# A change to a kernel

A Trainium2 kernel in raw Bass. Each change is traced through the code before it is run; then its result is given, and at the end why.

## The inputs

From the reference program:

~~~python
D_MODEL = 1024
BATCH = 1
SEQ = 512
DEPTH = 1
HEAD_DIM = 64
HEADS_PER_GROUP = 4
DILATION_GROUPS = ((128, 1), (512, 4), (2048, 16))
N_GROUPS = len(DILATION_GROUPS)
N_ATTN_HEADS = N_GROUPS * HEADS_PER_GROUP
ATTN_WIDTH = N_ATTN_HEADS * HEAD_DIM
ATTN_OUT_WIDTH = HEADS_PER_GROUP * HEAD_DIM
QUERY_BLOCK = 128
CONV_WIDTH = D_MODEL // 2
CONV_KERNEL = 31
N_BRANCHES = 2
SPLIT_POINTS = (ATTN_WIDTH, 2 * ATTN_WIDTH, 3 * ATTN_WIDTH, 3 * ATTN_WIDTH + 2 * CONV_WIDTH)
IN_COLS = 3 * ATTN_WIDTH + 2 * CONV_WIDTH + N_BRANCHES * D_MODEL
N_BUCKETS = 32
MAX_DISTANCE = 2048
N_EXPERTS = 16
N_EXPERT_GROUPS = 4
EXPERTS_PER_GROUP = N_EXPERTS // N_EXPERT_GROUPS
TOP_K = 2
D_FF_EXPERT = D_MODEL
MOE_BLOCK = 128
ALPHA = (2 * DEPTH) ** 0.25
BETA = (8 * DEPTH) ** -0.25
LN_EPS = 1e-5
kernel_name = "hybrid_dilated_attn_conformer_grouped_moe_deepnorm"
_drawn_inputs = setup_inputs
def setup_inputs(seed: int = 0) -> dict:
    key = jax.random.key(seed)
    ks = jax.random.split(key, 18)
    f32 = jnp.float32
    def nrm(k, shape, fan_in, scale=1.0):
        return jax.random.normal(k, shape, f32) * (scale * fan_in ** -0.5)
    def gain(k, shape):
        return 1.0 + 0.02 * jax.random.normal(k, shape, f32)
    def small(k, shape):
        return 0.02 * jax.random.normal(k, shape, f32)
    x = jax.random.normal(ks[0], (BATCH, SEQ, D_MODEL), f32)
    w_in = nrm(ks[1], (DEPTH, D_MODEL, IN_COLS), D_MODEL)
    w_in = w_in.at[..., 2 * ATTN_WIDTH:3 * ATTN_WIDTH].multiply(BETA)
    return {
        "x": x,
        "w_in": w_in,
        "w_attn_out": nrm(ks[2], (DEPTH, ATTN_OUT_WIDTH, D_MODEL), ATTN_OUT_WIDTH),
        "w_conv_out": nrm(ks[3], (DEPTH, CONV_WIDTH, D_MODEL), CONV_WIDTH),
        "w_o": nrm(ks[4], (DEPTH, D_MODEL, D_MODEL), D_MODEL, BETA),
        "conv_w": nrm(ks[5], (DEPTH, CONV_KERNEL, CONV_WIDTH), CONV_KERNEL),
        "conv_b": small(ks[6], (DEPTH, CONV_WIDTH)),
        "conv_ln_g": gain(ks[7], (DEPTH, CONV_WIDTH)),
        "conv_ln_b": small(ks[8], (DEPTH, CONV_WIDTH)),
        "ln_mix_g": gain(ks[9], (DEPTH, D_MODEL)),
        "ln_mix_b": small(ks[10], (DEPTH, D_MODEL)),
        "expert_w_gate_up": nrm(ks[11], (DEPTH, N_EXPERTS, D_MODEL, 2 * D_FF_EXPERT), D_MODEL, BETA),
        "expert_w_down": nrm(ks[12], (DEPTH, N_EXPERTS, D_FF_EXPERT, D_MODEL), D_FF_EXPERT, BETA),
        "ln_ffn_g": gain(ks[13], (DEPTH, D_MODEL)),
        "ln_ffn_b": small(ks[14], (DEPTH, D_MODEL)),
        "router_w": nrm(ks[15], (D_MODEL, N_EXPERTS), D_MODEL),
        "rel_bias": 0.5 * jax.random.normal(ks[16], (N_BUCKETS, N_ATTN_HEADS), f32),
    }
def setup_inputs(seed=0):
    import zlib
    import numpy as np
    out = dict(_drawn_inputs(seed))
    spreads = {}
    factors = {'conv_b': 6.404,
     'conv_ln_g': 25.363,
     'conv_ln_b': 64.631,
     'ln_ffn_g': 20.876,
     'ln_ffn_b': 21.752,
     'rel_bias': 20.761,
     'ln_mix_b': 2.702,
     'w_attn_out': 3.86}
    for name, (base, spread) in spreads.items():
        noise = np.random.default_rng([zlib.crc32(name.encode()), seed]).standard_normal(out[name].shape)
        drawn = base * np.exp(spread * noise) if base else spread * noise
        out[name] = __import__('jax').numpy.asarray(drawn.astype(out[name].dtype))
    for name, factor in factors.items():
        out[name] = (out[name] * factor).astype(out[name].dtype)
    return out
~~~

## The kernel

This version passes the check below. Parts that the changes do not touch are left out, as marked.

~~~python
from contextlib import ExitStack
import math
import numpy as np
import concourse.bass as bass
from concourse import mybir
F32 = mybir.dt.float32
F32R = mybir.dt.float32r
I32 = mybir.dt.int32
ALU = mybir.AluOpType
ACT = mybir.ActivationFunctionType
AX = mybir.AxisListType
P = 128
D = 1024
S = 512
NT = S // P
KT = D // P
HD = 64
# ... lines 18 to 20 left out
GW = HPG * HD
# ... lines 22 to 27 left out
NE = 16
# ... lines 29 to 34 left out
CH = 2048
CC = CH // KT
RM, HM = 3, 2
RE = 16
GU, DN = 8, 4
TAB = 32
MAXOV = TAB - 1 - NE
HALF = P // 2
STRIP = 32
STACK = 32 + HPG
FRONT = KT // 2
SHARE = (2, 3, 1, 1, 1, 4, 2, 6, 1, 3, 3, 3, 3, 3, 2, 2)
WIDE = 7
BY_PLACE = (0, 1, WIDE, 5, 9, 10, 11, 12, 13, 6, 14, 15, 2, 3, 4, 8)
FIXED = NE - 1
SECOND = TAB - 1
SKIP = 8 * S
STEPS = [(i, half) for i in range(FIXED) for half in ((None,) if SHARE[i] <= 3 else (0, 1))]
EXTRA = len(STEPS) - FIXED
# ... lines 54 to 60 left out
    i, half = STEPS[j]
# ... lines 62 to 66 left out
def downs(half):
    return DN if half is None else DN // 2
def chunk_places():
    gate, down, at = [], [], 0
    for j, (i, half) in enumerate(STEPS):
# ... lines 72 to 77 left out
GATE_AT, DOWN_AT, STATIC = chunk_places()
SPLIT = {GATE_AT[j] + c for j, (_, half) in enumerate(STEPS) if half is not None for c in range(gates(half))}
LATE = STATIC - 12 * FIXED
# ... lines 81 to 83 left out
    for half in range(2):
# ... lines 85 to 94 left out
NM = len(CHUNKS)
# ... lines 96 to 120 left out
    plan, at = {}, 0
# ... lines 122 to 133 left out
def build(nc, x, w_in, w_attn_out, w_conv_out, w_o, conv_w, conv_b, conv_ln_g, conv_ln_b,
# ... lines 135 to 137 left out
    with ctx:
        base = (nc.sbuf_base + 63) // 64 * 64
        KB = 1024
        def at(name, shape, dt, kb):
            return nc.alloc_sbuf_tensor_at(name, shape, dt, offset=base + int(kb * KB)).ap()
        def sem(name):
            return ctx.enter_context(nc.semaphore(name))
# ... lines 145 to 151 left out
        x1 = at("x1", [P, NT, D], F32, 88)
# ... lines 153 to 162 left out
        xt = at("xt", [P, NT, D], F32, 144)
# ... lines 164 to 171 left out
        lnm = at("lnm", [P, 2, D], F32, 116)
        csil = at("csil", [P, 2, S], F32, 128)
        RAW_KB = (184.5, 160, 168.5, 176.5, 152, 40, 48, 32, 56, 72, 64, 80, 0, 8, 16, 24)
        raw_e = [at(f"raw_e{s}", [P, CH], F32, RAW_KB[s]) for s in range(RE)]
        xe = [at(f"xe{s}", [P, D], F32, (104, 108)[s]) for s in range(2)]
        xe2 = at("xe2", [HALF, D], F32, 112)
        ye2 = at("ye2", [HALF, D], F32, 112)
        ye = [at(f"ye{s}", [P, D], F32, (116, 120)[s]) for s in range(2)]
        pe_sel = at("pe_sel", [P, 2, NT, P], F32, 128)
        wide = at("wide", [P, TAB, NE], F32, 132)
# ... lines 182 to 188 stand in the diff
        lnf = at("lnf", [P, 2, D], F32, RAW_KB[6])
        small = [194.5]
        def tiny(name, shape, dt=F32):
            n = int(np.prod(shape[1:])) * 4
            t = at(name, shape, dt, small[0])
            small[0] += (n + 31) // 32 * 32 / KB
            return t
        ident = tiny("ident", [P, P])
# ... lines 197 to 202 left out
        cst = tiny("cst", [P, 112])
# ... lines 204 to 207 left out
        stats = tiny("stats", [P, NT, 2, 6])
        mv = tiny("mv", [P, NT, 2])
# ... lines 210 to 224 left out
        gwt = tiny("gwt", [P, 2, NT])
# ... lines 226 to 231 left out
        warm = tiny("warm", [P, 1])
# ... lines 233 to 236 left out
        rows = tiny("rows", [P, NT, 2, 2], I32)
# ... lines 238 to 251 left out
        ps = ctx.enter_context(nc.psum_tensor("ps", [P, 8, S], F32)).ap()
# ... lines 253 to 257 left out
        raw_in_m = [sem(f"raw_in_m{s}") for s in range(RM)]
        SHARED = {5: 1, 6: 2, 7: 0}
        raw_in = [raw_in_m[SHARED[s]] if s in SHARED else sem(f"raw_in{s}") for s in range(RE)]
        M_USES = [len(range(SHARED[s], NM, RM)) if s in SHARED else 0 for s in range(RE)]
        front_in, front_hi, front_lo = sem("front_in"), sem("front_hi"), sem("front_lo")
        hi_ready, lo_ready = sem("hi_ready"), sem("lo_ready")
        chunk_used = sem("chunk_used")
        token_in = [sem(f"token_in{t}") for t in range(NT)]
        sq_in, tab_in, cw_in, ln_in, small_in = (sem(n) for n in
                                                       ("sq_in", "tab_in", "cw_in", "ln_in", "small_in"))
        cleared = sem("cleared")
        cw_T, cw_ready = sem("cw_T"), sem("cw_ready")
        xT_done, xh_ready, xl_ready = sem("xT_done"), sem("xh_ready"), sem("xl_ready")
        gt_mm, gt_sb, grow_out, gt_out, bm_in = (sem(n) for n in ("gt_mm", "gt_sb", "grow_out", "gt_out", "bm_in"))
        mix_split = sem("mix_split")
        proj_done, proj_evac, pair_used = sem("proj_done"), sem("proj_evac"), sem("pair_used")
        glu_sig, glu_done = sem("glu_sig"), sem("glu_done")
        conv_op = sem("conv_op")
        att_s, s_add, s_max, att_exp, r_den, att_p = (sem(n) for n in
                                                      ("att_s", "s_add", "s_max", "att_exp", "r_den", "att_p"))
        att_t, pt_evac, att_o, o_evac = sem("att_t"), sem("pt_evac"), sem("att_o"), sem("o_evac")
        ln_den, lse_ready, lse_T, mixv, mix_exp, mix_F, mixc, aT_sum, aT_hi, aT_ready = (
            sem(n) for n in ("ln_den", "lse_ready", "lse_T", "mixv", "mix_exp", "mix_F", "mixc", "aT_sum", "aT_hi",
                             "aT_ready"))
        cT_done, cstat, cnorm, cb_T, c_silu, c_hi, c_ready = (
            sem(n) for n in ("cT_done", "cstat", "cnorm", "cb_T", "c_silu", "c_hi", "c_ready"))
        sig1, sig0 = sem("sig1"), sem("sig0")
        mcv, mga, merged_sum, m_hi, m_ready = (sem(n) for n in ("mcv", "mga", "merged_sum", "m_hi", "m_ready"))
        xr_in, wo_done, wo_used, lnv, x1_ready = (
            sem(n) for n in ("xr_in", "wo_done", "wo_used", "lnv", "x1_ready"))
        x1_T, x1T_sb, logits, rv, r_exp, sel_ready, rank_mm, tables = (
            sem(n) for n in ("x1_T", "x1T_sb", "logits", "rv", "r_exp", "sel_ready", "rank_mm", "tables"))
        newton, residual = sem("newton"), sem("residual")
# ... lines 291 to 297 stand in the diff
        xe_late, second, xe_T, xt_ready = (sem(n) for n in ("xe_late", "second", "xe_T", "xt_ready"))
        silu_done, he_ready, he_T, hT_ready = (sem(n) for n in ("silu_done", "he_ready", "he_T", "hT_ready"))
        yc_ready, ye_ready, y_late, ye_free = (sem(n) for n in ("yc_ready", "ye_ready", "y_late", "ye_free"))
        y_out = [sem(f"y_out{s}") for s in range(2)]
# ... lines 302 to 309 stand in the diff
        wao_v = w_attn_out.rearrange("a (k p) c -> p (a k) c", p=P)
        wo_v = w_o.rearrange("a (k p) c -> p (a k) c", p=P)
        wgu_v = expert_w_gate_up.rearrange("a e (k p) c -> (a e) k p c", p=P)
        wgh_v = expert_w_gate_up.rearrange("a e (j k p) (t h c) -> (a e) h j p k t c", p=P, k=2, t=2, h=2)
        wdn_v = expert_w_down.rearrange("a e (c k p) n -> (a e) c p k n", p=P, k=2)
        x_v = x.rearrange("b (t p) d -> p (b t) d", p=P)
        out_v = out.rearrange("b (t p) d -> (b t) p d", p=P)
# ... lines 317 to 331 left out
            k = {"in": KT, "vpair": 4, "conv": CT, "attn": 2, "o": 2}[kind]
            return tile.rearrange("p (k c) -> p k c", k=k)
        def rows_of(i):
            n = slots_of(i)
            flat = xt_strip[i % 2] if isinstance(i, int) else xt_strip[1]
            return flat[:, 0:KT * n].rearrange("p (k c) -> p k c", c=n)
# ... lines 338 to 343 stand in the diff
        @block.sync
        def _(sp):
            def fetch(slot, src):
                dst = raw_e[slot]
                if len(src.shape) == 3:
                    dst = dst.rearrange("p (k c) -> p k c", k=2)
                sp.dma_start(dst, src).then_inc(raw_in[slot], 16)
            def fetch_half(slot, src):
                dst = raw_e[slot].rearrange("p (k t c) -> p k t c", k=2, t=2)
                for k in range(2):
                    sp.dma_start(dst[:, k], src[:, k]).then_inc(raw_in[slot], 16)
            def gate_source(e, half, c):
                if isinstance(e, int):
                    return wgu_v[e, c] if half is None else wgh_v[e, half, c]
                if half is None:
                    return wgu_v[bass.ds(e, 1)].rearrange("a c p n -> (a c) p n")[c]
                return wgh_v[bass.ds(e, 1)].rearrange("a h j p k t c -> (a h) j p k t c")[half][c]
            def down_source(e, c):
                return wdn_v[e, c] if isinstance(e, int) else wdn_v[bass.ds(e, 1)].rearrange(
                    "a c p k n -> (a c) p k n")[c]
            def load(p, src):
                sp.wait_ge(chunk_used, p - RE + 1)
                if p in SPLIT:
                    fetch_half(p % RE, src)
                else:
                    fetch(p % RE, src)
            def load_late(p, slot, src):
                sp.wait_ge(chunk_used, p - 11)
                fetch(slot, src)
            sp.dma_start(ident, c_square[0]).then_inc(sq_in, 16)
            for t in range(NT):
                sp.dma_start(xt[:, t], x_v[:, t]).then_inc(token_in[t], 16)
            for n in range(NM):
# ... lines 377 to 388 left out
                dst, src = in_tiles(raw_m[n % RM], n), mixer_source(n)
                if n == 0:
                    sp.dma_start(dst[:, 0:FRONT], src[:, 0:FRONT]).then_inc(front_in, 16)
                    dst, src = dst[:, FRONT:], src[:, FRONT:]
                sp.dma_start(dst, src).then_inc(raw_in_m[n % RM], 16)
# ... lines 394 to 409 left out
            for j in range(2, len(STEPS)):
# ... lines 411 to 415 left out
                before, part = STEPS[j - 1]
                for c in range(downs(part)):
                    load(DOWN_AT[j - 1] + c, down_source(ids[before], DN // 2 * (part or 0) + c))
            nblk = sp.value_load(eti[0:1, TAB:TAB + 1], min_val=0, max_val=MAXOV) + NE
# ... lines 420 to 446 left out
        def _(pool):
# ... lines 448 to 471 left out
            pool.dma_start(cst, c_square[3, :, 0:112]).then_inc(small_in, 16)
# ... lines 473 to 476 left out
            pool.dma_start(x1, x_v).then_inc(xr_in, 16)
            for j, v in enumerate((ln_mix_g, ln_mix_b)):
                pool.dma_start(lnm[:, j], bass.AP(v.tensor, 0, [[0, P], [1, D]])).then_inc(ln_in, 16)
# ... lines 480 to 484 left out
            for t in range(NT):
                pool.wait_ge(ln1_scaled, t + 1)
                pool.dma_start(x1n_v[t], x1[:, t]).then_inc(x1n_out, 16)
# ... lines 488 to 500 left out
            def scatter(i):
                n = min(slots_of(i), P)
                pool.wait_ge(ye_ready, i + 1)
# ... lines 504 to 520 left out
            for i in range(1, FIXED - 1):
                gather(i + 2)
                scatter(i - 1)
            scatter(FIXED - 2)
            pool.wait_ge(tables, 1)
            nblk = pool.value_load(eti[0:1, TAB:TAB + 1], min_val=0, max_val=MAXOV) + NE
            pool.wait_ge(y_out[0], FIXED // 2 * 16)
            pool.sem_inc(ye_free, 1)
            def store_last(i, copies):
                pool.tensor_copy(sidx[0:HALF], slots[0:HALF, bass.ds(2 * i + 1, 1)]).then_inc(pidx, 1)
                pool.wait_ge(ye_ready, i + 1)
                pool.sem_inc(steps_begun, 1)
                pool.wait_ge(pidx, copies)
                pool.sem_inc(steps_begun, 1)
                store_rows(sidx[0:HALF], ye[0][0:HALF], y_late)
                pool.wait_ge(y_late, (i - FIXED + 2) * 16)
                pool.sem_inc(ye_free, 1)
            with pool.Fori(FIXED, nblk) as i:
                pool.wait_ge(xe_T, i)
                pool.sem_inc(steps_begun, 1)
                pool.tensor_copy(gidx[0:HALF], slots[0:HALF, bass.ds(2 * i + 2, 1)]).then_inc(pidx, 1)
                pool.wait_ge(pidx, (i - FIXED) * 2 + 1)
                pool.sem_inc(steps_begun, 1)
                fetch_rows(xe[1][0:HALF], gidx[0:HALF], x1n, xe_late)
# ... lines 545 to 559 stand in the diff
                pe.matmul(dst, a1, b1, start=first, stop=False)
                pe.matmul(dst, a2, b2, start=False, stop=False)
            def with_lo(dst, a, b, last):
                return pe.matmul(dst, a, b, start=False, stop=last)
            pe.wait_ge(pool_set, 1)
            for _ in range(9):
                pe.matmul(ps[:, 7, 0:P], ones, ones, start=True, stop=True)
            pe.wait_ge(sq_in, 16)
            for t in range(NT):
                pe.wait_ge(token_in[t], 16)
                for k in range(KT):
                    mm = pe.transpose(ps[:, k, t * P:(t + 1) * P], xt[:, t, k * P:(k + 1) * P], ident)
# ... lines 572 to 574 left out
            for _ in range(8):
                pe.transpose(ps[:, 0, 0:P], xt[:, 0, 0:P], ident)
# ... lines 577 to 641 left out
            for s in range(58):
# ... lines 643 to 696 left out
                n, first, last = chunk_of_step(s)
# ... lines 698 to 725 left out
                if s in (12, 13):
                    g, half = 0, s - 12
                    for q in range(2):
                        i = 2 * half + q
                        dst = ps[:, bank, q * GW:(q + 1) * GW]
# ... lines 731 to 787 left out
            for place, (c, t) in enumerate(order):
# ... lines 789 to 802 left out
                for half in range(2):
                    if c == 0:
                        pe.wait_ge(mga, 2 * t + half + 1)
                    col = slice(half * 512, (half + 1) * 512)
                    for k in range(2):
                        kk = 2 * c + k
# ... lines 809 to 811 left out
                    for k in range(2):
                        kk = 2 * c + k
# ... lines 814 to 830 left out
            for t in range(NT - 1):
                rest = NT - 1 - t
                mm = pe.matmul(ps[:, 1, (t + 1) * NE:NT * NE].rearrange("p (t e) -> p t e", e=NE), ones,
                               sel[:, t].unsqueeze(1).to_broadcast([P, rest, NE]), start=False, stop=(rest == 1),
                               skip_group_check=True)
# ... lines 836 to 856 left out
            def transpose_rows(i, done):
                n = min(slots_of(i), P)
                if not (isinstance(done, int) and done == 0):
                    pe.wait_ge(hT_ready, done)
                if isinstance(i, int):
                    pe.wait_ge(xe_in[i % 2], (i + 1) // 2 * 16)
                else:
                    pe.wait_ge(xe_late, (i - FIXED) * 16)
                    pe.sem_inc(steps_begun, 1)
                src = xe[i % 2] if isinstance(i, int) else xe[1]
                for k in range(KT):
                    mm = pe.transpose(ps[:, 6 + k // 4, k % 4 * n:(k % 4 + 1) * n], src[0:n, k * P:(k + 1) * P],
                                      ident[0:n, 0:n])
                if isinstance(i, int) and i == WIDE:
                    pe.wait_ge(second, 16)
                    for k in range(KT):
                        mm = pe.transpose(ps[:, 5, k * HALF:(k + 1) * HALF], xe2[:, k * P:(k + 1) * P],
                                          ident[0:HALF, 0:HALF])
                mm.then_inc(xe_T, 1)
            def gate_chunk(i, c, w, xt, bank):
                for g in range(strips_of(i)):
                    for s in range(4):
                        at_ = slice(s * STRIP, (s + 1) * STRIP)
                        mm = pe.matmul(ps[at_, bank + g], xt[:, c, g * STRIP:(g + 1) * STRIP],
                                       w[:, s * 512:(s + 1) * 512], start=(c == 0), stop=(c == GU - 1))
                mm.then_inc(chunk_used, 1)
            def half_gate_chunk(i, c, w, xt, bank):
                for k in (2 * c, 2 * c + 1):
                    for g in range(strips_of(i)):
                        for s in range(4):
                            at_ = slice(s * STRIP, (s + 1) * STRIP)
                            col = k % 2 * D + s * 256
                            mm = pe.matmul(ps[at_, bank + g // 2, g % 2 * 256:(g % 2 + 1) * 256],
# ... lines 890 to 913 stand in the diff
            def transpose_hidden(j, rows):
                pe.wait_ge(he_ready, j + 1)
                pe.wait_ge(xt_ready, rows)
                if not isinstance(j, int):
                    pe.sem_inc(steps_begun, 1)
                for g in range(banks_of(j)):
                    for b in range(4):
                        mm = pe.transpose(ps[:, 6 + g // 2, (g % 2 * 4 + b) * HALF:(g % 2 * 4 + b + 1) * HALF],
                                          strip[HALF:P, g, b * P:(b + 1) * P], ident[HALF:P, HALF:P])
                mm.then_inc(he_T, 1)
            def first_block():
# ... lines 925 to 927 left out
                for c in range(GU):
# ... lines 929 to 933 left out
                    gate_chunk(0, c, raw_e[c], rows_of(0), gate_bank(0))
                    if c == GU - 3:
                        pe.wait_ge(row_sb, KT // 2)
                        transpose_rows(1, 0)
            def gate_up(j):
                i, half = STEPS[j]
# ... lines 940 to 942 left out
                for c in range(gates(half)):
                    p = GATE_AT[j] + c
                    pe.wait_ge(raw_in[p % RE], landed(p))
                    if half is None:
                        gate_chunk(i, c, raw_e[p % RE], rows_of(i), gate_bank(j))
                    else:
                        half_gate_chunk(i, c, raw_e[p % RE], rows_of(i), gate_bank(j))
                if half != 0:
                    transpose_rows(i + 1, j)
            def down(j):
                i, half = STEPS[j]
                pe.wait_ge(hT_ready, j + 1)
                if i > 0 and half != 1:
                    pe.wait_ge(ye_ready, i)
                for c in range(downs(half)):
# ... lines 958 to 967 stand in the diff
                for c in range(GU):
# ... lines 969 to 994 stand in the diff
                act.wait_ge(raw_in_m[n % RM], 16 * (n // RM + 1))
                if n == PAIR + HM:
                    act.wait_ge(pair_used, 2)
                elif HM <= n < 24 + HM:
                    act.wait_ge(proj_done, STEP_END[n - HM] + 1)
                elif n >= HM:
                    act.wait_ge(wo_used, n - HM - 23)
                act.activation(hi_m[n % HM], raw_m[n % RM], ACT.Copy).then_inc(hi_ready, 1)
            def deviation(t, wait, n, done):
                act.wait_ge(wait, n)
                act.activation(sd[:, t], mv[:, t, 1:2], ACT.Sqrt, bias=cst[:, 36:37]).then_inc(done, 1)
            act.wait_ge(sq_in, 16)
            cut_at = FRONT * CC
            for k in range(KT):
                act.wait_ge(xT_done, k + 1)
                act.activation(xh[:, k], ps[:, k], ACT.Copy).then_inc(xh_ready, 1)
                if k == 1:
                    act.wait_ge(front_in, 16)
                    act.activation(hi_m[0][:, 0:cut_at], raw_m[0][:, 0:cut_at], ACT.Copy).then_inc(front_hi, 1)
            act.wait_ge(raw_in_m[0], 16)
            act.activation(hi_m[0][:, cut_at:], raw_m[0][:, cut_at:], ACT.Copy).then_inc(hi_ready, 1)
            def evacuate(s):
# ... lines 1017 to 1023 left out
                elif s in (12, 13):
                    act.activation(vv[0][:, 2 * (s - 12):2 * (s - 12) + 2],
                                   ps[:, s % 2].rearrange("p (i c) -> p i c", i=2), ACT.Copy).then_inc(proj_evac, 1)
                elif s in PAIR_STEPS:
                    act.activation(vv[1][:, s - 18], ps[:, s % 2, 0:GW], ACT.Copy)
                    act.activation(vv[2][:, s - 18], ps[:, s % 2, GW:2 * GW], ACT.Copy).then_inc(proj_evac, 1)
                elif s in QKV_STEPS:
# ... lines 1031 to 1034 left out
                    act.activation(qk[:, g % 2, r // 2, r % 2], ps[:, s % 2], ACT.Copy,
                                   scale=HD ** -0.5 if r < 2 else 1.0).then_inc(proj_evac, 1)
                elif s in G1_STEPS:
                    act.activation(sg1[:, s - 26], ps[:, s % 2], ACT.Copy).then_inc(proj_evac, 1)
                elif s in G0_STEPS:
                    if s == 34:
                        act.wait_ge(att_s, UNITS)
                    act.activation(sg0[:, s - 34], ps[:, s % 2], ACT.Copy).then_inc(proj_evac, 1)
# ... lines 1043 to 1052 left out
            def probs_T(u):
# ... lines 1054 to 1058 left out
                act.activation(pT[:, 0:w * S], ps[:, 4:4 + w].rearrange("p a c -> p (a c)"), ACT.Copy).then_inc(pt_evac, 1)
            def outputs_T(u):
# ... lines 1061 to 1065 left out
                act.activation(tokens(oT[:, g], g, i), src, ACT.Copy).then_inc(o_evac, 1)
            for s in range(58):
                n, first, last = chunk_of_step(s)
# ... lines 1069 to 1095 left out
                if s == 37:
                    act.wait_ge(mix_split, 2)
                    for row in (0, 32):
                        act.activation(pairs_r[row:row + HPG], spair, ACT.Copy).then_inc(mix_split, 1)
                if s == 39:
                    act.wait_ge(mixv, 10)
                    act.activation(lsR[0:HPG], lsT, ACT.Copy).then_inc(mix_split, 1)
                    for j in range(CT):
# ... lines 1104 to 1109 left out
                        act.activation(ch[:, j], csil[:, j % 2], ACT.Copy).then_inc(c_hi, 1)
# ... lines 1111 to 1113 left out
                if s == 42:
                    for m in range(2):
                        act.wait_ge(aT_sum, m + 1)
                        act.activation(aTh[:, m], oT[:, 0, m], ACT.Copy).then_inc(aT_hi, 1)
# ... lines 1118 to 1120 left out
                if s >= 51:
                    act.wait_ge(merged_sum, s - 50)
                    act.activation(xh[:, s - 51], sg1[:, s - 51], ACT.Copy).then_inc(m_hi, 1)
# ... lines 1124 to 1126 left out
            act.activation(xh[:, KT - 1], sg1[:, KT - 1], ACT.Copy).then_inc(m_hi, 1)
# ... lines 1128 to 1135 left out
            def standardise(t):
                act.wait_ge(nmr_ready, t + 1)
                act.activation(x1[:, t], x1[:, t], ACT.Identity, scale=rstd[:, t], bias=nmr[:, t]).then_inc(ln1_scaled, 1)
# ... lines 1139 to 1144 left out
            deviation(NT - 1, lnv, 4 * NT, lsd)
            z_T(NT - 1)
            act.activation(warm, cst[:, 36:37], ACT.Exp)
# ... lines 1148 to 1151 left out
            def silu(j, used):
                act.wait_ge(chunk_used, used)
                if not (isinstance(j, int) and j == 0):
# ... lines 1155 to 1157 left out
            def rows(i):
                act.wait_ge(xe_T, i)
                n = min(slots_of(i), P)
                dst = rows_of(i)
                for k in range(KT):
                    ins = act.activation(dst[:, k, 0:n], ps[:, 6 + k // 4, k % 4 * n:(k % 4 + 1) * n], ACT.Identity,
                                         scale=gb[:, 0, k:k + 1], bias=gb[:, 1, k:k + 1])
                if isinstance(i, int) and i == WIDE:
                    for k in range(KT):
                        ins = act.activation(dst[:, k, P:P + HALF], ps[:, 5, k * HALF:(k + 1) * HALF], ACT.Identity,
                                             scale=gb[:, 0, k:k + 1], bias=gb[:, 1, k:k + 1])
                ins.then_inc(xt_ready, 1)
            def output(i, used):
                n = strips_of(i)
# ... lines 1172 to 1178 stand in the diff
                    for g in range(n):
                        for o in range(2):
                            ins = act.activation(wide_rows(i, g, o),
                                                 ps[o * STRIP:(o + 1) * STRIP, g // 2, g % 2 * 256:(g % 2 + 1) * 256],
                                                 ACT.Copy)
                ins.then_inc(yc_ready, 1)
            n0 = slots_of(0)
            def picked(pair):
                act.wait_ge(row_T, pair + 1)
                for k in (2 * pair, 2 * pair + 1):
                    ins = act.activation(rows_of(0)[:, k], ps[:, 6 + pair % 2, k % 2 * P:k % 2 * P + n0], ACT.Identity,
                                         scale=gb[:, 0, k:k + 1], bias=gb[:, 1, k:k + 1])
                ins.then_inc(row_sb, 1)
            for pair in range(KT // 2):
                picked(pair)
            act.activation(warm, cst[:, 36:37], ACT.Silu)
            rows(1)
            silu(0, GU)
            for j in range(1, len(STEPS)):
                i, half = STEPS[j]
                silu(j, GATE_AT[j] + gates(half))
                if half != 0:
                    rows(i + 1)
                before, part = STEPS[j - 1]
                if part != 0:
                    output(before, DOWN_AT[j - 1] + downs(part))
            act.wait_ge(tables, 1)
            nblk = act.value_load(eti[0:1, TAB:TAB + 1], min_val=0, max_val=MAXOV) + NE
            with act.Fori(FIXED, nblk) as i:
# ... lines 1208 to 1220 stand in the diff
                    act.activation(ot[t], ot[t], ACT.Copy, scale=rstd[:, t]).then_inc(fin_s, 1)
        @block.vector
        def _(dve):
            def cut(n):
                dve.wait_ge(hi_ready, n + 1)
                dve.tensor_tensor(lo_m[n % HM], raw_m[n % RM], hi_m[n % HM].bitcast(F32), ALU.subtract).then_inc(lo_ready, 1)
            def inverse(t, root, done):
                r = rstd[:, t]
                dve.tensor_scalar(nw[:, t], mv[:, t, 1:2], EPS, None, ALU.add).then_inc(newton, 1)
# ... lines 1230 to 1258 left out
            for k in range(KT):
                dve.wait_ge(xh_ready, k + 1)
                dve.tensor_tensor(xl[:, k], ps[:, k], xh[:, k].bitcast(F32), ALU.subtract).then_inc(xl_ready, 1)
                if k == FRONT - 1:
                    dve.wait_ge(front_hi, 1)
                    dve.tensor_tensor(lo_m[0][:, 0:cut_at], raw_m[0][:, 0:cut_at], hi_m[0][:, 0:cut_at].bitcast(F32),
                                      ALU.subtract).then_inc(front_lo, 1)
            dve.wait_ge(hi_ready, 1)
            dve.tensor_tensor(lo_m[0][:, cut_at:], raw_m[0][:, cut_at:], hi_m[0][:, cut_at:].bitcast(F32),
                              ALU.subtract).then_inc(lo_ready, 1)
            def add_bias(u):
# ... lines 1270 to 1276 left out
                dst = sc[:, u % 2, :, :, 0:w]
                bias = bm12[:, g - 1] if g else bm if w > P else bm[:, :, :, P:2 * P]
                src = ps[:, 2:4, 0:2 * w].rearrange("p a (m w) -> p a m w", m=2)
                dve.tensor_tensor(dst, src, bias, ALU.add).then_inc(s_add, 1)
# ... lines 1281 to 1293 left out
            def mix(ins):
                mix_at[0] += 1
                ins.then_inc(mixv, 1)
                dve.wait_ge(mixv, mix_at[0])
            def merge_lo(d):
                dve.wait_ge(m_hi, d + 1)
                dve.tensor_tensor(xl[:, d], sg1[:, d], xh[:, d].bitcast(F32), ALU.subtract).then_inc(m_ready, 1)
            for s in range(59):
                n, first, last = chunk_of_step(min(s, 57))
# ... lines 1303 to 1404 left out
            def centre(t, rows, par, chain, done):
                dve.wait_ge(chain, 4 * t + 4)
                dve.scalar_tensor_tensor(rows, rows, mv[:, t, 0:1], par[:, 0], ALU.subtract, ALU.mult).then_inc(done, 1)
            def scale(t, rows, par, centred, inv, done):
# ... lines 1409 to 1411 left out
            def moments(t, rows, chain, at):
                dve.wait_ge(chain, at)
                for h in range(2):
                    dve.bn_stats(stats[:, t, h], rows[:, h * 512:(h + 1) * 512]).then_inc(chain, 1)
                dve.wait_ge(chain, at + 2)
                dve.bn_aggr(mv[:, t], stats[:, t]).then_inc(chain, 1)
# ... lines 1418 to 1436 left out
            for t in range(NT):
                dve.wait_ge(logits, t + 1)
                ins = dve.scalar_tensor_tensor(pr[:, t], ps[:, 2 * t, 0:NE], rstd[:, t, 0:1], lshift, ALU.mult, ALU.add)
# ... lines 1440 to 1508 left out
            def slot_addresses():
                first, more, which = dest[:, 0], dest[:, 1], dest[:, 2]
# ... lines 1511 to 1529 left out
            def block_table():
                at_ = iota[:, 0:TAB].unsqueeze(2).to_broadcast([P, TAB, NE])
# ... lines 1532 to 1539 left out
                link(dve.tensor_tensor(etf[:, FIXED:FIXED + NE], etf[:, FIXED:FIXED + NE], tmp, ALU.add))
                dve.tensor_copy(eti, etf).then_inc(tables, 1)
            def select(i):
                for t in range(NT):
                    ins = dve.tensor_scalar(pe_sel[:, i, t], iota, rank[:, t, i:i + 1], sel[:, t, i:i + 1],
                                            ALU.is_equal, ALU.mult)
                ins.then_inc(sel_blk, 1)
# ... lines 1547 to 1555 left out
            def two_banks(bank, parts=slice(0, P)):
                return ps[parts, bank:bank + 2].rearrange("p a c -> p (a c)")
            def multiply(j):
                n, bank = banks_of(j), gate_bank(j)
                dve.wait_ge(silu_done, j + 1)
                gate = strip[HALF:P, 0:n]
                dve.tensor_tensor(gate, gate, ps[HALF:P, bank:bank + n], ALU.mult).then_inc(he_ready, 1)
# ... lines 1563 to 1579 stand in the diff
                            ins = dve.tensor_tensor(dst[g * STRIP:(g + 1) * STRIP, o * 512:(o + 1) * 512],
                                                    ps[at_, g], strip[at_, g], ALU.add)
                else:
                    for g in range(n):
                        for o in range(2, 4):
                            ins = dve.tensor_copy(wide_rows(i, g, o),
                                                  ps[o * STRIP:(o + 1) * STRIP, g // 2, g % 2 * 256:(g % 2 + 1) * 256])
                ins.then_inc(ye_ready, 1)
            def gain_shift(t):
                dve.tensor_tensor(x1[:, t], x1[:, t], lnm[:, 0], ALU.mult).then_inc(ln1_gain, 1)
                dve.wait_ge(ln1_gain, t + 1)
                dve.tensor_tensor(x1[:, t], x1[:, t], lnm[:, 1], ALU.add).then_inc(x1_ready, 1)
                dve.wait_ge(x1_ready, t + 1)
                dve.tensor_scalar(x1[:, t], x1[:, t], ALPHA, None, ALU.mult).then_inc(residual, 1)
# ... lines 1594 to 1598 left out
            block_table()
            slot_addresses()
            gate_weights()
            multiply(0)
            hidden(0)
            dve.wait_ge(ln_in, 32)
            dve.wait_ge(row_T, KT // 2)
# ... lines 1606 to 1639 stand in the diff
    if dist < exact:
        return dist
    v = np.log(np.float32(dist) / np.float32(exact)) / np.float32(math.log(MAXDIST / exact)) * np.float32(NBUCKET - exact)
    return min(exact + int(v), NBUCKET - 1)
def constants():
    sq = np.zeros((5, P, P), np.float32)
    sq[0] = np.eye(P)
# ... lines 1647 to 1651 left out
    for place, at in enumerate(BY_PLACE):
# ... lines 1653 to 1698 left out
~~~

## The check

Each version is built for the chip and then run in the instruction-level simulator with its race detector on. The run must end, and the outputs must be finite and agree with the reference within bounds. A version can fail by a data race, a semaphore race, a deadlock, NaN or inf, wrong values, a read of memory that it has not written, or a refusal by the build. The simulator fills memory that was never written with NaN and refuses most reads of bytes that still belong to an earlier tile. The race detector takes semaphore waits and drains, with what follows from them, as order. Queue order serves between TensorE's matmuls and transposes, except in the row-tile case below; on another engine it does not order a compute instruction's write after an earlier compute instruction's read, whatever the distance. It also counts as data races, when nothing orders them, two engines on one PSUM bank and 32-partition quadrant, reads included; two matmuls from different row tiles of one tiling mode into one bank and quadrant; and two Pool instructions in which different Q7 cores both read or both write the same 16 partitions, the cores being counted from each operand's start partition. A wait on an engine's compute instruction covers its earlier compute instructions. Most reads of SBUF or PSUM bytes last written under another tensor's name are refused, padding included.

## Change 1, to the kernel above

~~~diff
--- before.py
+++ after.py
@@ -182,7 +182,8 @@
         wide2 = at("wide2", [P, TAB, NE], F32, 134)
         x1T = [at("x1T0", [P, D], F32, 128), at("x1T1", [P, D], F32, 132)]
         strip = at("strip", [P, 3, 512], F32, 136)
-        hT = at("hT", [P, 3, 4, 2, STRIP], F32, 142)
+        hT = [at(f"hT{s}", [P, 3, 4, 2, STRIP], F32, (142, 148)[s]) for s in range(2)]
+        gate_diag = at("gate_diag", [P, 2, NT, P], F32, 130)
         xt_strip = [at(f"xt_strip{s}", [P, KT * (3, 6)[s] * STRIP], F32, (145, 124)[s]) for s in range(2)]
         yt = [at(f"yt{t}", [P, 2, D], F32, (0, 8, 16, 24)[t]) for t in range(NT)]
         ot = [at(f"ot{t}", [P, D], F32, 32 + 4 * t) for t in range(NT)]
@@ -291,7 +292,8 @@
         ln1_scaled, ln1_gain = sem("ln1_scaled"), sem("ln1_gain")
         rwv, rw_sum, nmr_ready = sem("rwv"), sem("rw_sum"), sem("nmr_ready")
         row_T, row_sb, x1n_out = (sem(n) for n in ("row_T", "row_sb", "x1n_out"))
-        fin_w, fin_0, fin_last = sem("fin_w"), sem("fin_0"), sem("fin_last")
+        diag_ready, sum_ready, fin_last, hT_moved = (
+            sem(n) for n in ("diag_ready", "sum_ready", "fin_last", "hT_moved"))
         pool_set, lnf_in = sem("pool_set"), sem("lnf_in")
         idv, sel_blk, idx_mm = (sem(n) for n in ("idv", "sel_blk", "idx_mm"))
         xe_in = [sem(f"xe_in{s}") for s in range(2)]
@@ -302,8 +304,8 @@
         slots_clear, dest_ready, slots_out, slots_in, pidx = (
             sem(n) for n in ("slots_clear", "dest_ready", "slots_out", "slots_in", "pidx"))
         steps_begun = sem("steps_begun")
-        fin_s, fin_a, fv, fin_ready, lgv, crstd, lrstd, frstd, csd, lsd, fsd = (
-            sem(n) for n in ("fin_s", "fin_a", "fv", "fin_ready", "lgv", "crstd", "lrstd", "frstd", "csd", "lsd", "fsd"))
+        fin_s, fv, fin_ready, lgv, crstd, lrstd, frstd, csd, lsd, fsd = (
+            sem(n) for n in ("fin_s", "fv", "fin_ready", "lgv", "crstd", "lrstd", "frstd", "csd", "lsd", "fsd"))
         out_st = sem("out_st")
         win_v = w_in.rearrange("a (k p) c -> p (a k) c", p=P)
         wco_v = w_conv_out.rearrange("a (k p) c -> p (a k) c", p=P)
@@ -338,6 +340,7 @@
         def wide_rows(i, g, o):
             tile = ye[i % 2] if g < 4 else ye2
             return tile[g % 4 * STRIP:(g % 4 + 1) * STRIP, o * 256:(o + 1) * 256]
+        SUM_BANK = (2, 4, 6, 0)
         def landed(p):
             return 16 * (M_USES[p % RE] + p // RE + 1 + sum(q in SPLIT for q in range(p % RE, p + 1, RE)))
         block = ctx.enter_context(nc.Block())
@@ -545,15 +548,6 @@
                 pool.sem_inc(steps_begun, 1)
                 store_last(i - 1, (i - FIXED) * 2 + 2)
             store_last(nblk - 1, (nblk - FIXED) * 2 + 1)
-            pool.wait_ge(residual, 1)
-            pool.wait_ge(lnf_in, 32)
-            for t in range(1, NT + 1):
-                if t < NT:
-                    pool.wait_ge(fin_w, t)
-                    pool.tensor_tensor(ot[t], yt[t][:, 0], x1[:, t], ALU.add).then_inc(fin_a, 1)
-                if t >= 2:
-                    pool.wait_ge(fin_s, t - 1)
-                    pool.tensor_tensor(ot[t - 2], ot[t - 2], lnf[:, 1], ALU.add).then_inc(fin_ready, 1)
         @block.tensor
         def _(pe):
             def with_hi(dst, a1, b1, a2, b2, first):
@@ -890,24 +884,34 @@
                                            xt[:, k, g * STRIP:(g + 1) * STRIP], w[:, col:col + 256],
                                            start=(k == 0 and g % 2 == 0), stop=(k == KT - 1), skip_group_check=True)
                 mm.then_inc(chunk_used, 1)
-            def down_chunk(i, c, w):
+            def down_chunk(i, c, w, h):
                 for g in range(strips_of(i)):
                     for k in range(2):
                         for o in range(2):
                             at_ = slice((2 * k + o) * STRIP, (2 * k + o + 1) * STRIP)
                             kk = 2 * c + k
-                            mm = pe.matmul(ps[at_, g], hT[:, g, kk % 4, kk // 4],
+                            mm = pe.matmul(ps[at_, g], h[:, g, kk % 4, kk // 4],
                                            w[:, k * D + o * 512:k * D + (o + 1) * 512],
                                            start=(c == 0), stop=(c == DN - 1))
                 mm.then_inc(chunk_used, 1)
-            def half_down_chunk(i, half, c, w):
+            def last_down_chunk(c, w, h):
+                for k in (2 * c, 2 * c + 1):
+                    for g in range(SHARE[FIXED]):
+                        for s in range(4):
+                            at_ = slice(s * STRIP, (s + 1) * STRIP)
+                            col = k % 2 * D + s * 256
+                            mm = pe.matmul(ps[at_, 0, g * 256:(g + 1) * 256], h[:, g, k % 4, k // 4],
+                                           w[:, col:col + 256], start=(k == 0 and g == 0), stop=(k == KT - 1),
+                                           skip_group_check=True)
+                mm.then_inc(chunk_used, 1)
+            def half_down_chunk(i, half, c, w, h):
                 for k in (2 * c, 2 * c + 1):
                     for g in range(strips_of(i)):
                         for s in range(4):
                             at_ = slice(s * STRIP, (s + 1) * STRIP)
                             col = k % 2 * D + s * 256
                             mm = pe.matmul(ps[at_, g // 2, g % 2 * 256:(g % 2 + 1) * 256],
-                                           hT[:, g // 2, g % 2 * 2 + k % 2, k // 2], w[:, col:col + 256],
+                                           h[:, g // 2, g % 2 * 2 + k % 2, k // 2], w[:, col:col + 256],
                                            start=(half == 0 and k == 0 and g % 2 == 0), stop=(half == 1 and k == 3),
                                            skip_group_check=True)
                 mm.then_inc(chunk_used, 1)
@@ -958,10 +962,13 @@
                     p = DOWN_AT[j] + c
                     pe.wait_ge(raw_in[p % RE], landed(p))
                     if half is None:
-                        down_chunk(i, c, raw_e[p % RE])
+                        down_chunk(i, c, raw_e[p % RE], hT[j % 2])
                     else:
-                        half_down_chunk(i, half, c, raw_e[p % RE])
-            USES = [M_USES[s] + STATIC // RE + sum(q in SPLIT for q in range(s, STATIC, RE)) for s in range(RE)]
+                        half_down_chunk(i, half, c, raw_e[p % RE], hT[j % 2])
+                    if c == downs(half) - 2 and j + 1 < len(STEPS):
+                        following, part = STEPS[j + 1]
+                        transpose_hidden(j + 1, following if part == 0 else following + 1)
+            USES = [M_USES[s] + len(range(s, STATIC, RE)) + sum(q in SPLIT for q in range(s, STATIC, RE)) for s in range(RE)]
             def late_gate_up(i):
                 pe.wait_ge(xt_ready, i)
                 pe.wait_ge(he_ready, i + EXTRA)
@@ -969,26 +976,45 @@
                     pe.wait_ge(raw_in[c], (i - FIXED + USES[c] + 1) * 16)
                     gate_chunk(i, c, raw_e[c], rows_of(i), gate_bank(i))
                 transpose_rows(i + 1, i + EXTRA)
-            def late_down(i, first, nth):
+            def late_down(i, first, nth, h, following=None):
                 pe.wait_ge(hT_ready, i + EXTRA + 1)
                 pe.wait_ge(ye_ready, i)
+                if following is not None:
+                    pe.wait_ge(hT_moved, following - FIXED + 1)
+                    pe.sem_inc(steps_begun, 1)
                 for c in range(DN):
                     pe.wait_ge(raw_in[first + c], (nth + USES[first + c]) * 16)
-                    down_chunk(i, c, raw_e[first + c])
+                    last_down_chunk(c, raw_e[first + c], h)
+                    if following is not None and c == DN - 2:
+                        transpose_hidden(following + EXTRA, following + 1)
             first_block()
             transpose_hidden(0, 1)
             for j in range(1, len(STEPS)):
-                i, half = STEPS[j]
                 gate_up(j)
                 down(j - 1)
-                transpose_hidden(j, i if half == 0 else i + 1)
             pe.wait_ge(tables, 1)
             nblk = pe.value_load(eti[0:1, TAB:TAB + 1], min_val=0, max_val=MAXOV) + NE
             with pe.Fori(FIXED, nblk) as i:
                 late_gate_up(i)
-                late_down(i - 1, GU, i - FIXED + 1)
-                transpose_hidden(i + EXTRA, i + 1)
-            late_down(nblk - 1, 0, nblk - FIXED + 1)
+                late_down(i - 1, GU, i - FIXED + 1, hT[0], i)
+            late_down(nblk - 1, 0, nblk - FIXED + 1, hT[1])
+            def add_rows(t, rows, stationary, last):
+                for half in range(2):
+                    mm = pe.matmul(ps[:, SUM_BANK[t] + half], stationary, rows[:, half * 512:(half + 1) * 512],
+                                   start=False, stop=last)
+                    if last:
+                        mm.then_inc(sum_ready, 1)
+            pe.wait_ge(residual, NT)
+            pe.wait_ge(diag_ready, 1)
+            pe.wait_ge(ye_ready, nblk)
+            for t in range(NT):
+                for half in range(2):
+                    pe.matmul(ps[:, SUM_BANK[t] + half], ident, x1[:, t, half * 512:(half + 1) * 512],
+                              start=True, stop=False)
+            for t in range(NT):
+                pe.wait_ge(token_in[t], 32)
+                add_rows(t, yt[t][:, 0], gate_diag[:, 0, t], False)
+                add_rows(t, yt[t][:, 1], gate_diag[:, 1, t], True)
         @block.scalar
         def _(act):
             def cut(n):
@@ -1172,7 +1198,13 @@
                 act.wait_ge(chunk_used, used)
                 if not (isinstance(i, int) and i == 0):
                     act.wait_ge(ye_ready, i)
-                if n <= 3:
+                if not isinstance(i, int):
+                    act.wait_ge(ye_free, i - FIXED + 2)
+                    for g in range(n):
+                        for o in range(2):
+                            ins = act.activation(ye[0][g * STRIP:(g + 1) * STRIP, o * 256:(o + 1) * 256],
+                                                 ps[o * STRIP:(o + 1) * STRIP, 0, g * 256:(g + 1) * 256], ACT.Copy)
+                elif n <= 3:
                     ins = act.activation(strip[0:HALF, 0:n], ps[HALF:P, 0:n], ACT.Copy)
                 else:
                     act.wait_ge(y_out[i % 2], i // 2 * 16)
@@ -1208,13 +1240,10 @@
                 silu(i + EXTRA, i * 12 + LATE + GU)
                 rows(i + 1)
                 output(i - 1, i * 12 + LATE + GU + DN)
+            act.activation(warm, cst[:, 36:37], ACT.Sqrt)
             output(nblk - 1, nblk * 12)
             for t in range(NT):
-                if t + 1 < NT:
-                    act.wait_ge(token_in[t + 1], 32)
-                    act.activation(yt[t + 1][:, 0], yt[t + 1][:, 0], ACT.Copy, scale=gwt[:, 0, t + 1:t + 2]
-                                   ).then_inc(fin_w, 1)
-                deviation(t, fv, 4 * t + 4, fsd)
+                deviation(t, fv, 3 * t + 3, fsd)
                 if t + 1 < NT:
                     act.wait_ge(frstd, 3 * t + 3)
                     act.wait_ge(lgv, t + 1)
@@ -1563,17 +1592,27 @@
             def hidden(j):
                 n = banks_of(j)
                 dve.wait_ge(he_T, j + 1)
-                dve.tensor_copy(hT[:, 0:n].rearrange("p g b h c -> p (g b h c)"), two_banks(6)[:, 0:n * 256]
+                dst = hT[j % 2] if isinstance(j, int) else hT[1]
+                dve.tensor_copy(dst[:, 0:n].rearrange("p g b h c -> p (g b h c)"), two_banks(6)[:, 0:n * 256]
                                 ).then_inc(hT_ready, 1)
-            def output(i):
+            def output(i, used=None):
                 n = strips_of(i)
                 dst = ye[i % 2] if isinstance(i, int) else ye[0]
-                dve.wait_ge(yc_ready, i + 1)
+                if isinstance(i, int):
+                    dve.wait_ge(yc_ready, i + 1)
+                else:
+                    dve.wait_ge(chunk_used, used)
+                    dve.wait_ge(ye_free, i - FIXED + 2)
+                if isinstance(i, int) and i >= 2:
+                    dve.wait_ge(y_out[i % 2], i // 2 * 16)
                 if not isinstance(i, int):
-                    dve.wait_ge(ye_free, i - FIXED + 2)
-                elif i >= 2:
-                    dve.wait_ge(y_out[i % 2], i // 2 * 16)
-                if n <= 3:
+                    for g in range(n):
+                        for o in range(2, 4):
+                            if g == n - 1 and o == 3:
+                                dve.wait_ge(yc_ready, i + 1)
+                            ins = dve.tensor_copy(ye[0][g * STRIP:(g + 1) * STRIP, o * 256:(o + 1) * 256],
+                                                  ps[o * STRIP:(o + 1) * STRIP, 0, g * 256:(g + 1) * 256])
+                elif n <= 3:
                     for g in range(n):
                         for o in range(2):
                             at_ = slice(o * STRIP, (o + 1) * STRIP)
@@ -1606,34 +1645,42 @@
             dve.wait_ge(x1n_out, 16 * NT)
             for t in range(NT):
                 gain_shift(t)
+            dve.engine_nop().then_inc(hT_moved, 1)
+            for k in range(2):
+                for t in range(NT):
+                    ins = dve.tensor_scalar(gate_diag[:, k, t], ident, gwt[:, k, t:t + 1], None, ALU.mult)
+            ins.then_inc(diag_ready, 1)
             for j in range(1, len(STEPS)):
                 multiply(j)
+                hidden(j)
                 before, part = STEPS[j - 1]
                 if part != 0:
                     output(before)
-                hidden(j)
             dve.wait_ge(tables, 1)
             nblk = dve.value_load(eti[0:1, TAB:TAB + 1], min_val=0, max_val=MAXOV) + NE
             with dve.Fori(FIXED, nblk) as i:
                 multiply(i + EXTRA)
-                output(i - 1)
                 hidden(i + EXTRA)
-            output(nblk - 1)
-            dve.wait_ge(residual, NT)
+                output(i - 1, i * 12 + LATE + GU + DN)
+                dve.wait_ge(hT_ready, i + EXTRA + 1)
+                dve.tensor_copy(hT[0][:, 0:SHARE[FIXED]], hT[1][:, 0:SHARE[FIXED]]).then_inc(hT_moved, 1)
+            output(nblk - 1, nblk * 12)
             dve.wait_ge(lnf_in, 32)
+            def add_shift(t):
+                dve.wait_ge(fin_s, t + 1)
+                dve.tensor_tensor(ot[t], ot[t], lnf[:, 1], ALU.add).then_inc(fin_ready, 1)
             for t in range(NT):
-                o = ot[t]
-                dve.wait_ge(token_in[t], 32)
-                if t == 0:
-                    dve.scalar_tensor_tensor(o, yt[t][:, 0], gwt[:, 0, t:t + 1], x1[:, t], ALU.mult, ALU.add
-                                             ).then_inc(fin_0, 1)
-                    dve.wait_ge(fin_0, 1)
-                else:
-                    dve.wait_ge(fin_a, t)
-                dve.scalar_tensor_tensor(o, yt[t][:, 1], gwt[:, 1, t:t + 1], o, ALU.mult, ALU.add).then_inc(fv, 1)
-                moments(t, o, fv, 4 * t + 1)
-                centre(t, o, lnf, fv, lgv)
+                for half in range(2):
+                    dve.wait_ge(sum_ready, 2 * t + half + 1)
+                    dve.bn_stats(stats[:, t, half], ps[:, SUM_BANK[t] + half]).then_inc(fv, 1)
+                dve.wait_ge(fv, 3 * t + 2)
+                dve.bn_aggr(mv[:, t], stats[:, t]).then_inc(fv, 1)
+                dve.wait_ge(fv, 3 * t + 3)
+                dve.scalar_tensor_tensor(ot[t], two_banks(SUM_BANK[t]), mv[:, t, 0:1], lnf[:, 0], ALU.subtract, ALU.mult
+                                         ).then_inc(lgv, 1)
                 inverse(t, fsd, frstd)
+                if t > 0:
+                    add_shift(t - 1)
             scale(NT - 1, ot[NT - 1], lnf, lgv, frstd, fin_last)
 def bucket(dist):
     exact = NBUCKET // 2
~~~

### Trace

1. Diff in order.
 - Buffers: `hT` becomes two tiles at 142 and 148 KB. `gate_diag` is new at 130 KB.
 - Semaphores: `diag_ready`, `sum_ready` and `hT_moved` are new. `fin_w`, `fin_0` and `fin_a` go.
 - `SUM_BANK` is (2, 4, 6, 0).
 - Pool loses its two final adds per token tile.
 - PE: `h` is passed to the down functions, `last_down_chunk` works in bank 0, and `transpose_hidden(j + 1)` moves before a down's last chunk. `USES` changes form, and a final matmul sum is added.
 - ACT: the late `output` writes `ye[0]`, a `Sqrt` warm is added, and the `fv` counts change.
 - DVE: `hidden` comes before `output`, hT[1] is copied to hT[0], the diagonals are built, and statistics come from PSUM.

2. Space. One `hT` is 3·4·2·32·4 = 3072 B, so the two cover 142–145 and 148–151. `xt_strip0` is 3072 B at 145–148, and `raw_e4` starts at 152. `gate_diag` is 4096 B at 130–134. `xt_strip1` is 6144 B at 124–130 and ends where `gate_diag` begins. Among printed tiles, only older ones overlap.

3. Does `gate_diag` overwrite bytes still read? It covers `pe_sel`, `wide` and `x1T1`. DVE has waited `row_T` at KT//2, so PE's selection reads are over. `wide` is a DVE table. The waits `ln1_gain` and `x1_ready` in `gain_shift` are on later DVE instructions and cover its earlier accesses. The same waits put `gwt` from `gate_weights()` before its use as a scalar. `diag_ready` is on the last of eight writes and PE waits for it. Closed.

4. Counts. FIXED is 15 and two blocks are split (SHARE 4 and 6), so EXTRA = 2, with 17 steps, j = 0..16. The helper is partly left out. ACT's count `i*12+LATE+GU+DN` needs the downs of block 14 outside STATIC, giving STATIC = 180 − 4 = 176 and LATE = −4. At i = 15 this is 188 = 176 + 8 + 4. `len(range(s,176,16))` is 11 for all s, equal to 176//16, so `USES` is unchanged.

5. Fixed steps, j = 1. PE runs gate_up(1), then down(0), which waits hT_ready 1 and reads hT[0]. Before its last chunk it waits he_ready 2 and xt_ready, then transposes into banks 6 and 7. Is a cycle possible? multiply(1) needs only silu(1), which needs gate chunks already issued. ACT's rows(2) needs transpose_rows, also already issued. Middle, j = 8: multiply(8) follows output of step 6's block if that step ends a block. That output needs only down(6), which PE completed in an earlier iteration. hidden(8) needs the transpose inside down(7). down(7)'s `ye_ready` comes from DVE iteration 7. No cycle. For a half step downs = 2, so the transpose comes after chunk 0.

6. hT reuse. hidden(j) overwrites the tile that down(j−2) read. Its `he_T` comes from a transpose issued after all of down(j−2). The Trainium skill's TensorE page says matmuls start and complete in program order, so the wait covers those reads. Banks 6 and 7: down(j−1) waits hT_ready j before the transpose, so DVE's earlier read is over; xt_ready covers ACT's. These waits also separate the K=64 row tiles of the transposes.

7. Late loop. Step 16 is even, so block 14 lies in hT[0], as `late_down(i-1, ..., hT[0], i)` expects. Trip 15 waits hT_moved 1, given by the nop, then transposes, and DVE fills hT[1]. hT_ready becomes 18 = 15+2+1. DVE waits chunk_used 188 in `output`, so the reads of hT[0] are over before the copy overwrites it. Trip 16 waits hT_moved 2 before both its down and its transpose, so the copy has finished reading hT[1] before hidden(18) overwrites it. After the last trip the newest block is in hT[1], which the final `late_down` reads. nblk is at least 16, so the loop always has a trip.

8. `last_down_chunk`. Blocks 14 and 15 have SHARE 2. Quadrant s holds output columns s·256, and g·256 selects the strip. At k = 0, g = 0 each quadrant starts and its bits clear. g = 1 has disjoint columns, finds clear bits and overwrites, as the Trainium skill's PSUM page describes. Later k accumulate up to k = 7. `h[:, g, k % 4, k // 4]` and the column `k%2*D` match the layout of `down_chunk`. This is a full contraction, so adding a `strip` half is no longer required.

9. Can ACT and DVE collide on bank 0? ACT reads quadrants 0 and 1, DVE reads 2 and 3. Both wait chunk_used. They write disjoint columns of `ye[0]` rows 0..63. Both wait ye_free: 1 for block 14, after y_out[0] reaches 112, and 2 for block 15, after y_late 16. DVE's last copy waits yc_ready, so ye_ready covers ACT too. The next late down waits ye_ready. Closed.

10. Final sum. PE waits residual 4, diag_ready 1 and ye_ready nblk. That last wait covers the final readers of bank 0, and through DVE order and yc_ready the earlier readers of all banks. The eight banks each get one start=True matmul of 512 fp32 over 128 partitions. Then two gated adds follow, with `token_in[t]` at 32 for `yt`. A diagonal stationary as lhsT gives gate·row. sum_ready is raised per half, so DVE reads bank 2 while PE writes bank 3, or other pairs, never the same one.

11. Final norm. `fv` rises three per tile: the waits 3t+2 and 3t+3 agree with ACT's 3t+3. `scalar_tensor_tensor` takes one PSUM tensor input and `lnf[:, 0]` from SBUF, which is legal. `ot` overlays raw slots 5 and 7, whose reads ended under chunk_used nblk·12, waited by DVE. lgv t+1 and frstd 3t+3 feed ACT's scaling for t = 0..2. `add_shift(t-1)` waits fin_s t and raises fin_ready three times, as the removed Pool code did. Tile 3 goes through `scale`. The lines of `inverse` and of the output stores are left out.

12. Weighing. The riskiest new access is the copy hT[1] to hT[0] against PE's down and the next hidden. The `chunk_used` wait in `output` and PE's `hT_moved` wait close it. What stays open is only left-out lines: tiles placed near 148 or 130 KB and silu's guards. No fault was found on printed lines, so the forecast is a pass.

Verdict before the run: it passes the check (chance of passing: 80 in 100).

### Result

The version passed the check. It also gave the right result on a Trainium2 chip.

## Why change 1 passed

A near version failed with a data race:

~~~text
PsumBankConflict: PSUM bank conflict (core 0): PE WRITE(ps) and the earlier Activation READ(ps) both use PSUM bank 0, partitions 0-31, and nothing orders them: the earlier instruction is Activation instruction #396 and engine PE is only synchronized with Activation instructions through #393.
Prior Instruction I-7878 : ACT Activation out=[dt.float32@ye0_104_set+32768:[[1024, 32], [1, 256]]] in=[dt.float32@ps_set+256:[[4096, 32], [1, 256]], 0, 1, 0] func=ActivationFunctionType.Copy 
[cut]
~~~

From that version to this one:

~~~diff
--- before.py
+++ after.py
@@ -1609,7 +1609,8 @@
                     for g in range(n):
                         for o in range(2, 4):
+                            if g == n - 1 and o == 3:
+                                dve.wait_ge(yc_ready, i + 1)
                             ins = dve.tensor_copy(ye[0][g * STRIP:(g + 1) * STRIP, o * 256:(o + 1) * 256],
                                                   ps[o * STRIP:(o + 1) * STRIP, 0, g * 256:(g + 1) * 256])
-                    dve.wait_ge(yc_ready, i + 1)
                 elif n <= 3:
                     for g in range(n):
~~~

The weak point is the late `output`, where ACT copies quadrants 0 and 1 of bank 0 into `ye[0]` and DVE copies quadrants 2 and 3. For the `late_down` after the loop, `pe.wait_ge(ye_ready, i)` is PE's only wait that follows the preceding `output`, and that semaphore is raised by DVE's last copy. From the second trip on, a `late_down` inside the loop also waits for a count of `hT_moved` that DVE raises after `output`. It speaks for ACT only if that copy was issued after `dve.wait_ge(yc_ready, i + 1)`. The guard `if g == n - 1 and o == 3:` puts the wait there.

In the near version the wait stood after the loop. `ins.then_inc(ye_ready, 1)` attaches to the last copy, already ahead of the wait, so it could fire while ACT was still reading. The message fits. The input at `ps_set+256` and output at `ye0_104_set+32768` (32 rows of 1024) are the ACT copy g = 1, o = 0. If #396 is that third of four copies, #393 is the instruction just before `output`, likely the last of `rows`. The PE write is not identified beyond bank 0, partitions 0-31; it is likely `last_down_chunk` in `late_down(nblk - 1, ...)` after the loop, which does not wait `hT_moved`.

The checker rule comes from the message and the task's check. The Trainium skill's PSUM page says such accesses to one bank and quadrant raise `PSUM_COLLISION` when they happen at the same time. The near version on a chip: not run.

The trace in hindsight. The forecast was right. Step 9 decided it: "DVE's last copy waits yc_ready, so ye_ready covers ACT too" is exactly the line in which the near version differs. No step that the verdict rests on is found false. Step 1 is wrong that Pool loses two final adds per token tile: the removed loop did six, with only one for tile 0 and one for tile 3. Step 5's "needs only down(6)" leaves out the waits of DVE's `output` on `yc_ready` and `y_out`. Step 3's list of older tiles under `gate_diag` (130 to 134 KB) is incomplete: `x1T0` and `csil`, both 128 to 132 KB, also overlap it. Step 4's STATIC = 176 was inferred with `chunk_places` left out; 176 + 8 + 4 = 188 agrees with 15·12 + 8. Step 12's open doubts, unseen tiles near 148 and 130 KB and the guards in `silu`, are settled by the result for the simulator and for the one reported chip output.

To carry over. When two engines share a copy-out and one engine's semaphore releases the PSUM bank, check that its wait on the other engine is issued before the very instruction that carries the increment, not merely before the `then_inc` line in the source.
